# A change to a kernel

A Trainium2 kernel in Tile. Each change is traced through the code before it is run; then its result is given, and at the end why.

## The inputs

From the reference program:

~~~python
D_MODEL = 2048
BATCH = 1
SEQ = 256
DEPTH = 1
CHUNK = 64
N_BRANCH = 4
BRANCH = 512
CONV_W = 3
GLA_HEADS = 4
GLA_DK = 64
GLA_DV = 128
GLA_KEY = GLA_HEADS * GLA_DK
GLA_LOW_RANK = 16
GLA_LOGIT_NORM = 16.0
DIFF_HEADS = 4
DIFF_D = 64
Q_BLOCK = 128
RWKV_HEADS = 8
RWKV_HD = 64
RWKV_DECAY_LORA = 96
RWKV_AAA_LORA = 96
RWKV_MV_LORA = 64
RWKV_GATE_LORA = 256
D_FF = -(-8 * D_MODEL // (3 * 256)) * 256
RMS_EPS = 1e-6
HEAD_EPS = 1e-5
RWKV_GN_EPS = 64e-5
NEG_INF = -1e30
CONV_SIZES = (BRANCH, BRANCH, BRANCH)
GLA_SIZES = (GLA_KEY, GLA_KEY, GLA_HEADS * GLA_DV, BRANCH, GLA_LOW_RANK)
DIFF_SIZES = (DIFF_HEADS * 2 * DIFF_D,) * 3
RWKV_SIZES = (BRANCH, BRANCH, BRANCH, RWKV_DECAY_LORA, RWKV_AAA_LORA, RWKV_GATE_LORA)
GATE_SIZE = N_BRANCH * D_MODEL
TOP_SIZES = (sum(CONV_SIZES), sum(GLA_SIZES), sum(DIFF_SIZES), sum(RWKV_SIZES), GATE_SIZE)
N_IN = sum(TOP_SIZES)
kernel_name = 'hybrid_chunk_causal_gated_merge'
_first_inputs = setup_inputs
~~~

The reference program's inputs, by name, type and shape:

~~~text
x: float32 [1, 256, 2048]
norm_mix_pre: float32 [1, 2048]
w_in: float32 [1, 2048, 14800]
conv_w: float32 [1, 3, 512]
gla_wa2: float32 [1, 16, 256]
gla_ba: float32 [1, 256]
gla_norm: float32 [1, 128]
diff_lq1: float32 [1, 64]
diff_lk1: float32 [1, 64]
diff_lq2: float32 [1, 64]
diff_lk2: float32 [1, 64]
diff_norm: float32 [1, 128]
rw_mu: float32 [1, 1984]
rw_w0: float32 [1, 512]
rw_w2: float32 [1, 96, 512]
rw_a0: float32 [1, 512]
rw_a2: float32 [1, 96, 512]
rw_g2: float32 [1, 256, 512]
rw_kk: float32 [1, 512]
rw_ka: float32 [1, 512]
rw_rk: float32 [1, 512]
rw_lnw: float32 [1, 512]
rw_lnb: float32 [1, 512]
rw_v0: float32 [0, 512]
rw_v1: float32 [0, 512, 64]
rw_v2: float32 [0, 64, 512]
w_branch: float32 [1, 4, 512, 2048]
w_out: float32 [1, 2048, 2048]
norm_mix_post: float32 [1, 2048]
norm_ffn_pre: float32 [1, 2048]
w_gate: float32 [1, 2048, 5632]
w_up: float32 [1, 2048, 5632]
w_down: float32 [1, 5632, 2048]
norm_ffn_post: float32 [1, 2048]
~~~

## The kernel

This version passes the check below. Parts that the changes do not touch are left out, as marked.

~~~python
import math
import numpy as np
import concourse.bass as bass
import concourse.tile as tile
from concourse import mybir
F32 = mybir.dt.float32
F32R = mybir.dt.float32r
I32 = mybir.dt.int32
AF = mybir.ActivationFunctionType
ALU = mybir.AluOpType
AX = mybir.AxisListType
PSUM = bass.MemoryType.PSUM
VCOL = {}
_n = 0
for _k, _w in (("mu", 16), ("w0", 4), ("a0", 4), ("kk", 4), ("ka", 4), ("rk", 4), ("lnw", 4),
               ("lnb", 4), ("conv", 12), ("ba", 2), ("gnorm", 1), ("dnorm", 1), ("pre", 16), ("ffn", 16)):
    VCOL[_k] = (_n, _w)
    _n += _w
NVEC = _n
CCOL = {}
_n = 0
for _k, _w in (("ident", 128), ("bones", 128), ("am", 128), ("reset", 256), ("sel", 32),
# ... lines 23 to 25 left out
NCST = _n
LAMBDA_INIT = 0.8 - 0.6 * math.exp(0.0)
def const_table():
    c = np.zeros((128, NCST), np.float32)
    def put(k, a):
        o, w = CCOL[k]
        c[:, o:o + w] = a.reshape(128, w)
# ... lines 33 to 50 left out
    put("cst", np.tile(np.array([-0.5, 0, 0, 0]), (128, 1)))
    return c
def level_table():
    lev = np.zeros((128, 6, 128), np.float32)
    p = np.arange(128)
    s, t = p[:, None], p[None, :]
    for l in range(6):
        lev[:, l] = (s >> (l + 1) == t >> (l + 1)) & ((s >> l) & 1 == 0) & ((t >> l) & 1 == 1)
    return lev
class Env:
    pass
def rwkv_mixer(e, Zr, Zk, Zv, Zl, wa, g2, out_hi, out_lo):
    tc, nc = e.tc, e.nc
    V, S, G, T = nc.vector, nc.scalar, nc.gpsimd, nc.tensor
    vec, ident = e.vec, e.ident
    def m4(name, shape=(128, 4, 256), dt=F32):
        return e.M.tile(list(shape), dt, tag="m4", name=name)
    def pair(name, shape):
        return [m4(name, shape) for _ in range(2)]
    def vc(k, i, p=128):
        o = VCOL[k][0] + i
        return vec[:p, o:o + 1]
    def vb(k, n):
        o, w = VCOL[k]
        return vec[:, o:o + w].unsqueeze(2).to_broadcast([128, w, n])
    zm = {}
    for q, (n, Z) in enumerate((("l", Zl), ("k", Zk), ("r", Zr), ("v", Zv))):
# ... lines 78 to 109 left out
    C = m4("C")
# ... lines 111 to 113 left out
    G.tensor_tensor(Pm, C, LW, op=ALU.subtract)
    S.activation(Pm, Pm, AF.Exp)
    P = m4("P")
    S.activation(P, C, AF.Exp)
    Pi = m4("Pi")
    S.activation(Pi, C, AF.Exp, scale=-1.0)
    Pc = e.M.tile([128, 4, 4], F32, tag="Pc", name="Pc")
    G.tensor_copy(Pc, P.rearrange("p f (c t) -> p f c t", t=64)[:, :, :, 63])
    KK = m4("KK")
    G.tensor_tensor(KK, zm["k"], vb("kk", 256), op=ALU.mult)
    sq = m4("sq")
    S.activation(sq, KK, AF.Square)
    ps = e.ps()
    rn = e.M.tile([128, 2, 8], F32, tag="rn", name="rn")
# ... lines 128 to 131 left out
    G.tensor_tensor(rn, rn, e.mhalf.unsqueeze(2).to_broadcast([128, 2, 8]), op=ALU.pow)
    RR = m4("RR", (128, 2, 512))
# ... lines 134 to 143 left out
    KP = m4("KP")
# ... lines 145 to 148 left out
    V.tensor_scalar(A, A, 0.5, 0.5, op0=ALU.mult, op1=ALU.add)
    V.tensor_tensor(A, A, KK, op=ALU.mult)
    RK = m4("RK")
    G.tensor_tensor(RK, zm["r"], KP, op=ALU.mult)
    G.tensor_tensor(RK, RK, vb("rk", 256), op=ALU.mult)
    BV = m4("BV")
# ... lines 155 to 158 left out
    QA = pair("QA", (128, 2, 4, 2, 64))
    KB = pair("KB", (128, 2, 4, 2, 64))
# ... lines 161 to 164 left out
        V.tensor_tensor(o3(KB, 0), v3(A), v3(Pi), op=ALU.mult)
        G.tensor_tensor(o3(KB, 1), v3(KP), v3(Pi), op=ALU.mult)
# ... lines 167 to 170 left out
    W = [W2[c // 2][:, c % 2] for c in range(4)]
# ... lines 172 to 183 left out
    AM, KBT = [], []
# ... lines 185 to 200 left out
    ud = e.dram.tile([64, 32, 64], F32, name="ud")
    for c in range(4):
        nc.gpsimd.dma_start(ud[:, 8 * c:8 * c + 8, :], AM[c][0:64, :, 0:64])
    D = m4("D", (64, 32, 32))
    for j in range(2):
        nc.gpsimd.dma_start(D[32 * j:32 * j + 32], ud[32 * j:32 * j + 32, :, 32 * j:32 * j + 32].rearrange("s m t -> m s t"))
    NN = m4("NN", (64, 32, 32))
    tmp = m4("tmp", (64, 32, 32))
    G.memset(NN, 0.0)
    nf = NN.rearrange("p a b -> p (a b)")
    G.memset(nf[:, 0:1024:33], 1.0)
    for k in range(31, 0, -1):
        w = 32 - k
        G.tensor_tensor(tmp[:, 0:k, 0:w], D[:, 0:k, k:k + 1].to_broadcast([64, k, w]),
                        NN[:, k:k + 1, k:32].to_broadcast([64, k, w]), op=ALU.mult)
        G.tensor_tensor(NN[:, 0:k, k:32], NN[:, 0:k, k:32], tmp[:, 0:k, 0:w], op=ALU.add)
    NT = tmp
    V.tensor_copy(NT[0:32], NN[0:32].rearrange("p a b -> p b a"))
    nd = e.dram.tile([64, 32, 32], F32, name="nd")
    td = e.dram.tile([32, 32, 32], F32, name="td")
    nc.gpsimd.dma_start(nd, NN)
    nc.gpsimd.dma_start(td, NT[0:32])
    N2t = pair("N", (64, 16, 64))
    N2 = m4("N2", (32, 32, 32))
    T1 = m4("T1", (32, 32, 32))
    nc.gpsimd.dma_start(N2, nd[32:64].rearrange("m s t -> s m t"))
    nc.gpsimd.dma_start(T1, td.rearrange("m s t -> s m t"))
    for hf in range(2):
        ms = slice(16 * hf, 16 * hf + 16)
        N = N2t[hf]
        G.memset(N[32:64, :, 0:32], 0.0)
        nc.gpsimd.dma_start(N[0:32, :, 0:32], nd[16 * hf:16 * hf + 16].rearrange("m s t -> s m t"))
        nc.gpsimd.dma_start(N[32:64, :, 32:64], nd[32 + 16 * hf:48 + 16 * hf].rearrange("m s t -> s m t"))
        Zt = m4("Zt", (32, 16, 32))
        ps = e.ps()
        for mm in range(16):
            m = hf * 16 + mm
            T.matmul(ps[0:32, mm * 32:(mm + 1) * 32], AM[m // 8][0:32, m % 8, 32:64], T1[:, m, :], start=True, stop=True)
        V.tensor_copy(Zt, ps[0:32].rearrange("p (m x) -> p m x", m=16))
        ps = e.ps()
        for mm in range(16):
            T.matmul(ps[0:32, mm * 32:(mm + 1) * 32], Zt[:, mm, :], N2[:, hf * 16 + mm, :], start=True, stop=True)
        V.tensor_copy(N[0:32, :, 32:64], ps[0:32].rearrange("p (m x) -> p m x", m=16))
    hp = e.tc.high_priority(offset=2 * e.boost)
    hp.__enter__()
    pf = [e.psl(), e.psl()]
    Sb = None
    for c in range(4):
        p1 = e.ps()
        if c > 0:
            for ft in range(4):
                T.matmul(p1[:, ft * 128:(ft + 1) * 128], qa(ft, c), Sb[:, ft, :],
                         start=ft == 0, stop=False, skip_group_check=True)
        for h in range(8):
            T.matmul(p1[0:64, h * 64:(h + 1) * 64], AM[c][64:128, h, 0:64], W[c][64:128, h, :], start=(c == 0 and h == 0),
                     stop=h == 7, skip_group_check=True)
        X = e.M.tile([128, 8, 64], F32, tag="X", name="X", bufs=2)
        V.tensor_copy(X[0:64], p1[0:64].rearrange("p (h v) -> p h v", h=8))
        p2 = e.ps()
        for h in range(8):
            T.matmul(p2[0:64, h * 64:(h + 1) * 64], N2t[c // 2][:, (c % 2) * 8 + h, :], X[0:64, h, :], start=True, stop=True)
        V.tensor_copy(W[c][0:64], p2[0:64].rearrange("p (h v) -> p h v", h=8))
        for h in range(8):
            T.matmul(p1[64:128, h * 64:(h + 1) * 64], AM[c][:, h, 64:128], W[c][:, h, :], start=(c == 0 and h == 0),
                     stop=h == 7, skip_group_check=True)
        if c < 3:
            p3 = e.ps()
            for ft in range(4):
                T.matmul(p3[:, ft * 128:(ft + 1) * 128], KBT[c][:, ft, :], W[c][:, 2 * ft:2 * ft + 2, :].rearrange("p h v -> p (h v)"),
                         start=True, stop=True)
            MP = e.M.tile([128, 4, 128], F32, tag="MP", name="MP", bufs=1)
            G.tensor_tensor(MP, e.bones.unsqueeze(1).to_broadcast([128, 4, 128]), Pc[:, :, c:c + 1].to_broadcast([128, 4, 128]), op=ALU.mult)
            Sn = e.M.tile([128, 4, 128], F32, tag="Sb", name="Sb", bufs=2)
# ... lines 274 to 282 left out
        O = X
        Oq = e.M.tile([128, 8, 64], F32, tag="Oq", name="Oq", bufs=1)
        st = e.M.tile([128, 2, 8], F32, tag="st", name="st", bufs=2)
# ... lines 286 to 288 left out
        V.tensor_reduce(st[r, 0], O[r], axis=AX.X, op=ALU.add)
        V.tensor_scalar(st[r, 0], st[r, 0], 1.0 / 64, None, op0=ALU.mult)
        V.tensor_tensor(O[r], O[r], st[r, 0].unsqueeze(2).to_broadcast([64, 8, 64]), op=ALU.subtract)
        S.activation(Oq[r], O[r], AF.Square)
        V.tensor_reduce(st[r, 1], Oq[r], axis=AX.X, op=ALU.add)
        V.tensor_scalar(st[r, 1], st[r, 1], 1.0 / 64, 64e-5, op0=ALU.mult, op1=ALU.add)
        G.tensor_tensor(st[r, 1], st[r, 1], e.mhalf[64:128].to_broadcast([64, 8]), op=ALU.pow)
        V.tensor_tensor(O[r], O[r], st[r, 1].unsqueeze(2).to_broadcast([64, 8, 64]), op=ALU.mult)
# ... lines 297 to 299 left out
        if c < 3:
            hp = e.tc.high_priority(offset=2 * e.boost)
            hp.__enter__()
    hp.__exit__(None, None, None)
    OF = m4("OF")
# ... lines 305 to 307 left out
    G.tensor_tensor(OF, OF, BV, op=ALU.add)
    G.tensor_tensor(OF, OF, Gt, op=ALU.mult)
    S.copy(out_hi, OF)
    V.tensor_tensor(out_lo, OF, out_hi.bitcast(F32), op=ALU.subtract)
FMAX = 3.4028234663852886e38
def split_out(e, ps, gain, hi, lo):
    e.nc.scalar.activation(hi, ps, AF.Copy, scale=gain)
    e.nc.vector.scalar_tensor_tensor(lo, ps, gain, hi.bitcast(F32), op0=ALU.mult, op1=ALU.subtract)
def head_norm_out(e, po, i, mul, ot, scale4):
    nc = e.nc
    V, S = nc.vector, nc.scalar
    sq = e.T_.tile([128, 512], F32, tag="hsq", name="hsq")
    V.tensor_scalar(sq, po, 2.0 ** 64, -(2.0 ** 64), op0=ALU.min, op1=ALU.max)
    S.activation(sq, sq, AF.Square, scale=2.0 ** -8)
    st = e.T_.tile([128, 4], F32, tag="hst", name="hst", bufs=2)
    ok = e.T_.tile([128, 4], F32, tag="hok", name="hok", bufs=2)
    V.tensor_reduce(st, sq.rearrange("p (h x) -> p h x", h=4), axis=AX.X, op=ALU.add)
    top = FMAX * 2.0 ** -16
    V.tensor_scalar(ok, st, top, None, op0=ALU.is_le)
    V.tensor_scalar(st, st, top, 2.0 ** 16 * scale4 / 128.0, op0=ALU.min, op1=ALU.mult)
    V.tensor_scalar(st, st, scale4 * 1e-5, None, op0=ALU.add)
    e.nc.gpsimd.tensor_tensor(st, st, e.mhalf.to_broadcast([128, 4]), op=ALU.pow)
    V.tensor_tensor(st, st, ok, op=ALU.mult)
    for h in range(4):
        s = slice(h * 128, (h + 1) * 128)
        if mul is not None:
            V.scalar_tensor_tensor(ot[:, i, s], po[:, s], st[:, h:h + 1], mul[:, i, s], op0=ALU.mult, op1=ALU.mult)
        else:
            S.activation(ot[:, i, s], po[:, s], AF.Copy, scale=st[:, h:h + 1])
def to_features(e, ot, gain, hi, lo):
    T = e.nc.tensor
    for fp in range(2):
        ps = e.ps()
        for f in range(2):
            ft = 2 * fp + f
            for i in range(2):
                T.transpose(ps[:, f * 256 + i * 128:f * 256 + i * 128 + 128], ot[:, i, ft * 128:(ft + 1) * 128], e.ident)
        split_out(e, ps, gain, hi[:, 2 * fp:2 * fp + 2].rearrange("p f t -> p (f t)"),
                  lo[:, 2 * fp:2 * fp + 2].rearrange("p f t -> p (f t)"))
def gla_mixer(e, q, k, wl, v, g, wa2, out_hi, out_lo):
    nc = e.nc
    V, S, G, T = nc.vector, nc.scalar, nc.gpsimd, nc.tensor
    def m2(name):
        return e.M.tile([128, 2, 256], F32, tag="m2", name=name)
# ... lines 352 to 359 left out
    S.activation(x, x, AF.Exp, scale=-1.0)
    V.tensor_scalar(h, x, 2.0, None, op0=ALU.add)
    V.reciprocal(h, h)
    V.tensor_tensor(x, x, h, op=ALU.mult)
    V.tensor_tensor(s2, x, x, op=ALU.mult)
# ... lines 365 to 367 left out
    V.scalar_tensor_tensor(x, h, 1.0, x, op0=ALU.add, op1=ALU.mult)
# ... lines 369 to 373 left out
    scd = e.M.tile([128, 2, 2, 2, 128], F32, tag="m4", name="scd")
    scx = e.M.tile([128, 2, 2, 128], F32, tag="m2", name="scx")
    halves = (slice(0, 64), slice(64, 128))
    qk = m2("qk")
    G.tensor_tensor(qk, q, k, op=ALU.mult)
    ps = e.ps()
    dg = e.T_.tile([128, 2, 2, 2], F32, tag="dg", name="dg")
# ... lines 381 to 395 left out
        S.activation(d, d, AF.Exp, scale=-1.0)
        V.tensor_tensor(qe, q, d, op=ALU.mult)
        G.tensor_tensor(ke, k, d, op=ALU.mult)
# ... lines 399 to 412 left out
    V.tensor_tensor(qe, q, eq, op=ALU.mult)
    V.tensor_tensor(ke, k, ek, op=ALU.mult)
# ... lines 415 to 426 left out
    for hh, sl in enumerate(halves):
        for j in range(2):
            T.matmul(ps[:, hh, j * 128:(j + 1) * 128], ke[sl, j, 0:128], qe[sl, j, 128:256], start=True, stop=True)
    S.copy(scx.rearrange("p h j t -> p h (j t)"), ps[:, :, 0:256])
    th = e.M.tile([128, 2, 512], F32, tag="m4", name="th")
    S.activation(th, g, AF.Sigmoid)
    G.tensor_tensor(th, th, g, op=ALU.mult)
    ot = e.M.tile([128, 2, 512], F32, tag="m4", name="ot")
    for i in range(2):
        po = e.ps()
        for hd in range(4):
            hs = slice(hd * 128, (hd + 1) * 128)
            hh, j = hd % 2, hd // 2
            T.matmul(po[:, hs], scd[:, hh, i, j], v[:, i, hs], start=True, stop=i == 0)
            if i == 1:
                T.matmul(po[:, hs], scx[:, hh, j], v[:, 0, hs], start=False, stop=True)
        head_norm_out(e, po, i, th, ot, 1.0)
    o = VCOL["gnorm"][0]
    to_features(e, ot, e.vec[:, o:o + 1], out_hi, out_lo)
def diff_mixer(e, q, k, v, lq, out_hi, out_lo):
    nc = e.nc
    V, S, G, T = nc.vector, nc.scalar, nc.gpsimd, nc.tensor
    lam = e.T_.tile([128, 4], F32, tag="lam", name="lam")
    lp = e.T_.tile([128, 2, 64], F32, tag="lp", name="lp")
    V.tensor_tensor(lp, lq[:, 0:4:2, :], lq[:, 1:4:2, :], op=ALU.mult)
    V.tensor_reduce(lam[:, 0:2], lp, axis=AX.X, op=ALU.add)
    S.activation(lam[:, 0:2], lam[:, 0:2], AF.Exp)
    V.tensor_tensor(lam[:, 2:3], lam[:, 0:1], lam[:, 1:2], op=ALU.subtract)
    V.tensor_scalar(lam[:, 2:3], lam[:, 2:3], LAMBDA_INIT, None, op0=ALU.add)
    ot = e.M.tile([128, 2, 512], F32, tag="m4", name="ot")
    for i in range(2):
        n = 128 * (i + 1)
        p = e.M.tile([128, 8, n], F32, tag="m8" if i else "m4", name="p")
        for hp in range(2):
            ps = e.ps2()
            for m in range(2):
                sl = slice(64 * m, 64 * m + 64)
                for f in range(2):
                    T.matmul(ps[:, m, f * n:(f + 1) * n], q[sl, 2 * hp + f, i * 128:(i + 1) * 128], k[sl, 2 * hp + f, 0:n], start=True, stop=True)
            for f in range(2):
                h = 2 * hp + f
                V.scalar_tensor_tensor(p[:, 2 * h:2 * h + 2], e.dist[:, i, 0:n].unsqueeze(1).to_broadcast([128, 2, n]), 4.0 ** -(h + 1),
                                       ps[:, :, f * n:(f + 1) * n], op0=ALU.mult, op1=ALU.add)
        st = e.T_.tile([128, 8], F32, tag="st8", name="st8", bufs=2)
        V.tensor_reduce(st, p, axis=AX.X, op=ALU.max)
        V.tensor_tensor(p, p, st.unsqueeze(2).to_broadcast([128, 8, n]), op=ALU.subtract)
        S.activation(p, p, AF.Exp)
        sm = e.T_.tile([128, 4, 2], F32, tag="sm8", name="sm8", bufs=2)
        V.tensor_reduce(sm.rearrange("p h m -> p (h m)"), p, axis=AX.X, op=ALU.add)
        V.reciprocal(sm, sm)
        V.tensor_scalar(sm[:, :, 1], sm[:, :, 1], lam[:, 2:3], None, op0=ALU.mult)
        pt = e.M.tile([128, i + 1, 4, 128], F32, tag="m4", name="pt")
        for h in range(4):
            V.tensor_scalar(p[:, 2 * h + 1], p[:, 2 * h + 1], sm[:, h, 1:2], None, op0=ALU.mult)
            V.scalar_tensor_tensor(p[:, 2 * h], p[:, 2 * h], sm[:, h, 0:1], p[:, 2 * h + 1], op0=ALU.mult, op1=ALU.subtract)
        for kt in range(i + 1):
            ps = e.ps()
            for h in range(4):
                T.transpose(ps[:, h * 128:(h + 1) * 128], p[:, 2 * h, kt * 128:(kt + 1) * 128], e.ident)
            S.copy(pt[:, kt].rearrange("p h t -> p (h t)"), ps)
        po = e.ps()
        for h in range(4):
            for kt in range(i + 1):
                T.matmul(po[:, h * 128:(h + 1) * 128], pt[:, kt, h], v[:, kt, h * 128:(h + 1) * 128], start=kt == 0, stop=kt == i)
        head_norm_out(e, po, i, None, ot, 1.0 / (1.0 - LAMBDA_INIT) ** 2)
    o = VCOL["dnorm"][0]
    to_features(e, ot, e.vec[:, o:o + 1], out_hi, out_lo)
def conv_mixer(e, cu, b, rB, y, out_hi, out_lo):
    nc = e.nc
    V, S = nc.vector, nc.scalar
    o = VCOL["conv"][0]
    for ft in range(4):
        w = [e.vec[:, o + 4 * j + ft:o + 4 * j + ft + 1] for j in range(3)]
        V.tensor_scalar(y[:, ft], cu[:, ft, 0:256], w[0], None, op0=ALU.mult)
        V.scalar_tensor_tensor(y[:, ft], cu[:, ft, 1:257], w[1], y[:, ft], op0=ALU.mult, op1=ALU.add)
        V.scalar_tensor_tensor(y[:, ft], cu[:, ft, 2:258], w[2], y[:, ft], op0=ALU.mult, op1=ALU.add)
    for p in range(2):
        V.tensor_tensor(y[:, 2 * p:2 * p + 2], y[:, 2 * p:2 * p + 2], b[p], op=ALU.mult)
        V.tensor_tensor(y[:, 2 * p:2 * p + 2], y[:, 2 * p:2 * p + 2], rB.unsqueeze(1).to_broadcast([128, 2, 256]), op=ALU.mult)
    S.copy(out_hi, y)
    V.tensor_tensor(out_lo, y, out_hi.bitcast(F32), op=ALU.subtract)
COL = {"c0": 0, "c1": 1, "c2": 2, "gqk": 3, "gv": 4, "dq": 6, "dv": 8, "rr": 9, "rk": 10, "rv": 11, "gate": 12}
class Stream:
    def __init__(self, e, ring):
        self.e, self.ring = e, ring
    def chunk(self, ap, w=512, into=None):
        e, nc = self.e, self.e.nc
        with e.tc.high_priority(offset=e.boost):
            raw = self.ring.tile([128, 2, 512], F32, tag="raw", name="raw", bufs=e.nraw)
            nc.sync.dma_start(raw[:, :, :w], ap)
            hi, lo = into or [self.ring.tile([128, 2, 512], F32R, tag=t, name=t, bufs=e.nhi) for t in ("hi", "lo")]
            nc.scalar.copy(hi[:, :, :w], raw[:, :, :w])
            nc.vector.tensor_tensor(lo[:, :, :w], raw[:, :, :w], hi[:, :, :w].bitcast(F32), op=ALU.subtract)
        return hi, lo
def hybrid_kernel(tc, x, xt, w_l, w_in, w_branch, w_out, w_gate, w_up, w_down, post_mix, post_ffn, wa2_d, w2_d, a2_d, g2_d, lq_d,
                  vec_d, cst_d, lev_d, out):
    from contextlib import ExitStack
    nc = tc.nc
    V, S, G, T = nc.vector, nc.scalar, nc.gpsimd, nc.tensor
    e = Env()
    e.tc, e.nc = tc, nc
    e.boost, e.mix, e.nraw, e.nhi = 200000, 100000, 4, 3
    mm = T.matmul
    with ExitStack() as ctx:
        base = ctx.enter_context(tc.tile_pool(name="base", bufs=1))
        ring = ctx.enter_context(tc.tile_pool(name="ring", bufs=1))
        hpool = ctx.enter_context(tc.tile_pool(name="hpool", bufs=1))
        accp = ctx.enter_context(tc.tile_pool(name="accp", bufs=1))
        e.dram = ctx.enter_context(tc.tile_pool(name="dr", bufs=1, space=bass.MemoryType.DRAM))
        mmp = ctx.enter_context(tc.tile_pool(name="mmp", bufs=1, space=PSUM))
        stream = Stream(e, ring)
        def bank():
            return mmp.tile([128, 512], F32, tag="mm", name="mm", bufs=4)
        vec = base.tile([128, NVEC], F32, name="vec")
        e.vec = vec
        half = base.tile([128, 8], F32, name="half")
        e.half = half
        ident = base.tile([128, 128], F32, name="ident")
        e.ident = ident
        e.mhalf = base.tile([128, 1], F32, name="mhalf")
        V.memset(e.mhalf, -0.5)
        S.copy(half[:, 0:1], e.mhalf)
        def vc(k, i):
            o = VCOL[k][0] + i
            return vec[:, o:o + 1]
        def rms(ssum, n, eps):
            V.tensor_scalar(ssum, ssum, 1.0 / n, eps, op0=ALU.mult, op1=ALU.add)
            G.tensor_tensor(ssum, ssum, e.mhalf.to_broadcast(list(ssum.shape)), op=ALU.pow)
        def gemm_tok(w, lhs, nk, banks, pairs=()):
            kc = 0
            while kc < nk // 2:
                run = [kc, kc + 1] if kc in pairs else [kc]
                ch = [stream.chunk(w(c)) for c in run]
                for i in range(2) if len(run) > 1 else (None,):
                    for c, (hi, lo) in zip(run, ch):
                        for k in range(2):
                            kt = 2 * c + k
                            ah, al = lhs(kt)
                            for i_ in range(2) if i is None else (i,):
                                ts = slice(i_ * 128, (i_ + 1) * 128)
                                mm(banks[i_], ah[:, ts], hi[:, k, :], start=kt == 0, stop=False)
                                mm(banks[i_], ah[:, ts], lo[:, k, :], start=False, stop=False)
                                mm(banks[i_], al[:, ts], hi[:, k, :], start=False, stop=kt == nk - 1)
                kc += len(run)
        def columns(w, g):
            return lambda kc: w[kc, g]
        def gemm_feat(src, w, tiles, banks, before=None):
            for kc in range(8):
                if before:
                    before(kc)
                hi, lo = stream.chunk(src(kc), w)
                for k in range(2):
                    kt = 2 * kc + k
                    for j, (o, wd) in enumerate(tiles):
                        ps = banks[j // 2][:wd, (j % 2) * 256:(j % 2) * 256 + 256]
                        first, last = kt == 0 and j % 2 == 0, kt == 15
                        cs = slice(o, o + wd)
                        mm(ps, hi[:, k, cs], hT_hi[:, kt, :], start=first, stop=False, skip_group_check=True)
                        mm(ps, hi[:, k, cs], hT_lo[:, kt, :], start=False, stop=False, skip_group_check=True)
                        mm(ps, lo[:, k, cs], hT_hi[:, kt, :], start=False, stop=last, skip_group_check=True)
        def lhs_h(kt):
            return hT_hi[:, kt, :], hT_lo[:, kt, :]
        hT_hi = hpool.tile([128, 16, 256], F32R, tag="hT_hi", name="hT_hi")
        hT_lo = hpool.tile([128, 16, 256], F32R, tag="hT_lo", name="hT_lo")
        acc = accp.tile([128, 2, 2048], F32, name="acc")
        xr = x.rearrange("(i p) d -> p i d", p=128)
        ones = base.tile([128, 1], F32, name="ones")
        V.memset(ones, 1.0)
        rst = base.tile([128, 2], F32, name="rst")
        rB = base.tile([128, 256], F32, name="rB")
        rB2 = base.tile([128, 256], F32, name="rB2")
        rb2 = lambda t, p=slice(0, 128): t[p].unsqueeze(1).to_broadcast([p.stop - p.start, 2, 256])
        xT = acc.rearrange("p i (k t) -> p (i k) t", t=256)
        KQ = (0, 2, 4, 8, 12, 16)
        def x_piece(q):
            with tc.high_priority(offset=e.boost * (1 if q else 2)):
                if q == 0:
                    nc.sync.dma_start(xT[:, 0:2], xt[:, 0:2])
                    nc.sync.dma_start(vec, vec_d)
                else:
                    nc.sync.dma_start(xT[:, KQ[q]:KQ[q + 1]], xt[:, KQ[q]:KQ[q + 1]])
                for kt in range(KQ[q], KQ[q + 1]):
                    split_out(e, xT[:, kt], vc("pre", kt), hT_hi[:, kt], hT_lo[:, kt])
        def x_norm():
            with tc.high_priority(offset=e.mix):
                sq = [e.M.tile([128, 4, 256], F32, tag="m4", name="sqx") for _ in range(2)]
                for q in range(4):
                    t = sq[min(q, 1)]
                    G.tensor_tensor(t, xT[:, 4 * q:4 * q + 4], xT[:, 4 * q:4 * q + 4], op=ALU.mult)
                    if q:
                        G.tensor_tensor(sq[0], sq[0], t, op=ALU.add)
                for n in (2, 1):
                    G.tensor_tensor(sq[0][:, 0:n], sq[0][:, 0:n], sq[0][:, n:2 * n], op=ALU.add)
                ps = e.ps()
                for i in range(2):
                    mm(ps[:, i:i + 1], sq[0][:, 0, i * 128:(i + 1) * 128], ones, start=True, stop=True)
                V.tensor_copy(rst, ps[:, 0:2])
                V.tensor_scalar(rst, rst, 1.0 / 2048.0, 1e-6, op0=ALU.mult, op1=ALU.add)
                G.tensor_tensor(rst, rst, e.mhalf.to_broadcast([128, 2]), op=ALU.pow)
                ps = e.ps()
                rr = e.M.tile([128, 2, 128], F32, tag="m4", name="rr")
                for i in range(2):
                    V.tensor_copy(rr[:, i], rst[:, i:i + 1].to_broadcast([128, 128]))
                    T.transpose(ps[:, i * 128:(i + 1) * 128], rr[:, i], ident)
                V.tensor_copy(rB, ps[:, 0:256])
                V.tensor_tensor(rB2, rB, rB, op=ALU.mult)
        with ExitStack() as mctx:
            mc = mctx.enter_context(tc.tile_pool(name="mc", bufs=1))
            PB = mctx.enter_context(tc.tile_pool(name="PB", bufs=1))
            mps = mctx.enter_context(tc.tile_pool(name="mps", bufs=1, space=PSUM))
            cst = mc.tile([128, NCST - 128], F32, name="cst")
            def cc(k):
                a, w = CCOL[k]
                return cst[:, a - 128:a - 128 + w]
            e.bones, e.am, e.reset = cc("bones"), cc("am"), cc("reset")
            e.sel = cc("sel").rearrange("p (f h) -> p f h", f=4)
            e.dist = cc("dist").rearrange("p (i t) -> p i t", i=2)
            e.lev = mc.tile([128, 6, 128], mybir.dt.uint8, name="lev")
            wa2 = mc.tile([128, 256], F32, name="wa2")
            glw = mc.tile([128, 256], F32, name="glw")
            lq = mc.tile([128, 4, 64], F32, name="lq")
            e.T_ = mc
            e.ps = lambda: mps.tile([128, 512], F32, tag="ps", name="ps", bufs=2)
            def gt_tile():
                return PB.tile([128, 1032], F32, tag="gt", name="gt", bufs=3)
            def out_pair(tag):
                return [PB.tile([128, 4, 256], F32R, tag=tag, name="oT", bufs=2) for _ in range(2)]
            def gates_and_branch(n, oT, first, done=None):
                for g in range(4):
                    bk = [bank(), bank()]
                    gemm_tok(columns(w_in, COL["gate"] + 4 * n + g), lhs_h, 16, bk)
                    gt = gt_tile()[:, 0:1024].rearrange("p (i n) -> p i n", i=2)
                    with tc.high_priority(offset=e.boost):
                        for i in range(2):
                            S.activation(gt[:, i], bk[i], AF.Sigmoid, scale=rst[:, i:i + 1])
                    bk = [bank(), bank()]
                    gemm_tok(columns(w_branch[n], g), lambda kt: (oT[0][:, kt], oT[1][:, kt]), 4, bk)
                    with tc.high_priority(offset=e.boost):
                        for i in range(2):
                            cs = acc[:, i, g * 512:(g + 1) * 512]
                            if first:
                                V.tensor_tensor(cs, gt[:, i], bk[i], op=ALU.mult)
                            else:
                                V.tensor_tensor(gt[:, i], gt[:, i], bk[i], op=ALU.mult)
                                G.tensor_tensor(cs, cs, gt[:, i], op=ALU.add)
                    if done:
                        done(g)
            two = lambda b: b.rearrange("p (f t) -> p f t", f=2)
            lev32 = gt_tile()[:, 0:768].rearrange("p (l t) -> p l t", l=6)
            oT_rwkv = out_pair("oR")
            with ExitStack() as rctx:
                R = rctx.enter_context(tc.tile_pool(name="R", bufs=1))
                pl = rctx.enter_context(tc.tile_pool(name="pl", bufs=1, space=PSUM))
                e.M = TagPool(R, {"m4": 16})
                e.psl = lambda: pl.tile([128, 512], F32, tag="psl", name="psl", bufs=2)
                Z = {}
                wa = e.M.tile([128, 2, 512], F32, tag="m4", name="wa")
                g2 = e.M.tile([128, 2, 512], F32, tag="m4", name="g2")
                with tc.high_priority(offset=3 * e.boost):
                    idle = e.M.tile([128, 256], F32, tag="m4", name="idle")
# ... lines 687 to 690 left out
                def first_x(kc):
                    if kc in (0, 1, 2, 4, 6):
                        x_piece((0, 1, 2, 4, 6).index(kc))
                    if kc == 7:
                        with tc.high_priority(offset=e.boost):
                            nc.sync.dma_start(ident, cst_d[:, CCOL["ident"][0]:CCOL["ident"][0] + 128])
                def then_tables(q):
                    def f(kc):
                        with tc.high_priority(offset=e.boost):
                            for dst, src in tables.get((q, kc), ()):
                                nc.sync.dma_start(dst, src)
                    return f
                tables = {("k", 1): [(wa[:96, 0], w2_d), (wa[:96, 1], a2_d)], ("k", 4): [(g2, g2_d.rearrange("(j p) n -> p j n", p=128))],
                          ("r", 0): [(cst, cst_d[:, 128:])], ("r", 4): [(wa2[96:112], wa2_d)],
                          ("v", 0): [(lq, lq_d.unsqueeze(0).to_broadcast([128, 4, 64]))], ("v", 4): [(lev32, lev_d)]}
                for q, c0 in (("l", None), ("k", COL["rk"]), ("r", COL["rr"]), ("v", COL["rv"])):
                    z = e.M.tile([128, 4, 257], F32, tag="m4", name="Z")
                    Z[q] = z
                    G.memset(z[:, :, 0:1], 0.0)
                    bk = [bank(), bank()]
                    if q == "l":
                        gemm_feat(lambda kc: w_l[kc], 464,
                                  [(0, 112), (112, 96), (208, 128), (336, 128)], bk, before=first_x)
                        x_norm()
                        o = VCOL["w0"][0]
                        V.tensor_scalar(half, vec[:, o:o + 8], 0.5, None, op0=ALU.mult)
                        V.tensor_tensor(z[:96, 0:2, 1:257], two(bk[0])[:96], rb2(rB, slice(0, 96)), op=ALU.mult)
                        V.tensor_tensor(glw[96:112], bk[0][96:112, 0:256], rB[96:112], op=ALU.mult)
                        V.tensor_tensor(z[:, 2:4, 1:257], two(bk[1]), rb2(rB), op=ALU.mult)
                    else:
                        gemm_feat(columns(w_in, c0), 512, [(128 * j, 128) for j in range(4)], bk, before=then_tables(q))
                        for p in range(2):
                            V.tensor_tensor(z[:, 2 * p:2 * p + 2, 1:257], two(bk[p]), rb2(rB), op=ALU.mult)
                V.tensor_copy(e.lev, lev32)
                with tc.high_priority(offset=e.mix):
                    rwkv_mixer(e, Z["r"], Z["k"], Z["v"], Z["l"], wa, g2, *oT_rwkv)
            oT = out_pair("oA")
            ct = gt_tile()[:, 0:1024].rearrange("p (f t) -> p f t", f=4)
            cu = gt_tile().rearrange("p (f t) -> p f t", f=4)
            G.memset(cu[:, :, 0:2], 0.0)
            bk = [bank(), bank()]
            ctiles = [(128 * j, 128) for j in range(4)]
            gemm_feat(columns(w_in, COL["c1"]), 512, ctiles, bk)
            for p in range(2):
                V.tensor_tensor(ct[:, 2 * p:2 * p + 2], two(bk[p]), rb2(rB2), op=ALU.mult)
            bk = [bank(), bank()]
            gemm_feat(columns(w_in, COL["c2"]), 512, ctiles, bk)
            for p in range(2):
                V.tensor_tensor(cu[:, 2 * p:2 * p + 2, 2:258], ct[:, 2 * p:2 * p + 2], two(bk[p]), op=ALU.mult)
            bk = [bank(), bank()]
            gemm_feat(columns(w_in, COL["c0"]), 512, ctiles, bk)
            conv_mixer(e, cu, [two(b) for b in bk], rB, ct, *oT)
            gates_and_branch(0, oT, True)
            with ExitStack() as sctx:
                P = sctx.enter_context(tc.tile_pool(name="S1", bufs=1))
                p2 = sctx.enter_context(tc.tile_pool(name="p2", bufs=1, space=PSUM))
                e.ps2 = lambda: p2.tile([128, 2, 512], F32, tag="ps2", name="ps2", bufs=1)
                e.M = TagPool(P, {"m4": 5, "m2": 13})
                oT = out_pair("oA")
                q = e.M.tile([128, 2, 256], F32, tag="m2", name="q")
                k = e.M.tile([128, 2, 256], F32, tag="m2", name="k")
                bk = [bank(), bank()]
                gemm_feat(columns(w_in, COL["gqk"]), 512, ctiles, bk)
                V.scalar_tensor_tensor(q, two(bk[0]), 0.125, rb2(rB), op0=ALU.mult, op1=ALU.mult)
                V.tensor_tensor(k, two(bk[1]), rb2(rB), op=ALU.mult)
                vg = []
                for c in range(2):
                    t = e.M.tile([128, 2, 512], F32, tag="m4", name="vg")
                    bk = [bank(), bank()]
                    gemm_tok(columns(w_in, COL["gv"] + c), lhs_h, 16, bk)
                    for i in range(2):
                        S.activation(t[:, i], bk[i], AF.Copy, scale=rst[:, i:i + 1])
                    vg.append(t)
                gla_mixer(e, q, k, glw, vg[0], vg[1], wa2, *oT)
            oT_gla = oT
            gates_and_branch(3, oT_rwkv, False)
            with ExitStack() as sctx:
                P = sctx.enter_context(tc.tile_pool(name="S2", bufs=1))
                p2 = sctx.enter_context(tc.tile_pool(name="p2", bufs=1, space=PSUM))
                e.ps2 = lambda: p2.tile([128, 2, 512], F32, tag="ps2", name="ps2", bufs=1)
                e.M = TagPool(P, {"m4": 6, "m8": 1})
                oT = out_pair("oR")
                qk = []
                for c in range(2):
                    t = e.M.tile([128, 4, 256], F32, tag="m4", name="qk")
                    bk = [bank(), bank()]
                    gemm_feat(columns(w_in, COL["dq"] + c), 512, ctiles, bk)
                    for p in range(2):
                        V.scalar_tensor_tensor(t[:, 2 * p:2 * p + 2], two(bk[p]), 0.125 if c == 0 else 1.0, rb2(rB), op0=ALU.mult, op1=ALU.mult)
                    qk.append(t)
                v = e.M.tile([128, 2, 512], F32, tag="m4", name="v")
                bk = [bank(), bank()]
                gemm_tok(columns(w_in, COL["dv"]), lhs_h, 16, bk)
                for i in range(2):
                    S.activation(v[:, i], bk[i], AF.Copy, scale=rst[:, i:i + 1])
                diff_mixer(e, qk[0], qk[1], v, lq, *oT)
            L = mctx.enter_context(tc.tile_pool(name="L", bufs=1))
            tp = mctx.enter_context(tc.tile_pool(name="tp", bufs=1, space=PSUM))
            mT_hi = L.tile([128, 16, 256], F32R, name="mT_hi")
            mT_lo = L.tile([128, 16, 256], F32R, name="mT_lo")
            xs = L.tile([128, 2, 2048], F32, name="xs")
            gain = L.tile([128, 2048], F32, name="gain")
            mg = L.tile([128, 2, 2048], F32, name="mg")
            sq = L.tile([128, 512], F32, name="sq", bufs=1)
            ssq = L.tile([128, 2, 4], F32, name="ssq")
            s1 = L.tile([128, 2], F32, name="s1")
            s1c = L.tile([128, 2], F32, name="s1c")
            tbank = [lambda: tp.tile([128, 512], F32, tag="tp", name="tp", bufs=2), e.ps]
            def merged(g):
                with tc.high_priority(offset=e.boost):
                    for kp in (2 * g, 2 * g + 1):
                        ps = tbank[kp % 2]().rearrange("p (k t) -> p k t", k=2)
                        for k in range(2):
                            for i in range(2):
                                T.transpose(ps[:, k, i * 128:(i + 1) * 128], acc[:, i, (2 * kp + k) * 128:(2 * kp + k + 1) * 128], ident)
                        hi = mT_hi[:, 2 * kp:2 * kp + 2]
                        S.copy(hi, ps)
                        V.tensor_tensor(mT_lo[:, 2 * kp:2 * kp + 2], ps, hi.bitcast(F32), op=ALU.subtract)
            gates_and_branch(1, oT_gla, False)
            nc.gpsimd.dma_start(xs, xr)
            nc.gpsimd.dma_start(gain, post_mix.unsqueeze(0).to_broadcast([128, 2048]))
            gates_and_branch(2, oT, False, merged)
            for g in range(4):
                bk = [bank(), bank()]
                gemm_tok(columns(w_out, g), lambda kt: (mT_hi[:, kt], mT_lo[:, kt]), 16, bk, (6,) if g == 3 else ())
                cs = slice(g * 512, (g + 1) * 512)
# ... lines 817 to 821 left out
            h2_hi = hpool.tile([128, 16, 256], F32R, tag="hT_hi", name="h2_hi")
            h2_lo = hpool.tile([128, 16, 256], F32R, tag="hT_lo", name="h2_lo")
            def residual(g, i, pool):
                cs = slice(g * 512, (g + 1) * 512)
                if pool:
                    S.activation(x2[:, i, cs], mg[:, i, cs], AF.Copy, scale=s1c[:, i:i + 1])
                    G.tensor_tensor(x2[:, i, cs], x2[:, i, cs], xs[:, i, cs], op=ALU.add)
                else:
                    V.scalar_tensor_tensor(x2[:, i, cs], mg[:, i, cs], (s1c if g else s1)[:, i:i + 1], xs[:, i, cs], op0=ALU.mult, op1=ALU.add)
# ... lines 831 to 855 left out
            r2 = base.tile([128, 2, 2], F32, name="r2")
# ... lines 857 to 862 left out
        with ExitStack() as fctx:
            F = fctx.enter_context(tc.tile_pool(name="F", bufs=1))
            aT = F.tile([128, 44, 256], F32, name="aT")
            gain = F.tile([128, 2048], F32, name="gain2")
            nc.gpsimd.dma_start(gain, post_ffn.unsqueeze(0).to_broadcast([128, 2048]))
            with tc.tile_pool(name="tq", bufs=1, space=PSUM) as tq:
                for g in range(11):
                    bg, bu = [bank(), bank()], [bank(), bank()]
                    lhs2 = lambda kt: (h2_hi[:, kt], h2_lo[:, kt])
                    sg = F.tile([128, 2, 512], F32, tag="sg", name="sg", bufs=2)
# ... lines 873 to 879 left out
                    for kp in range(2):
                        ps = tq.tile([128, 2, 256], F32, tag="tq", name="tq", bufs=4)
# ... lines 882 to 885 left out
            wd = fctx.enter_context(tc.tile_pool(name="wd", bufs=1, space=PSUM))
            fg = F.tile([128, 2, 2048], F32, name="fg")
            sq = F.tile([128, 512], F32, name="sqf", bufs=2)
            ssq = F.tile([128, 2, 4], F32, name="ssqf")
            s1 = F.tile([128, 2], F32, name="s1f")
            for hf in range(2):
                bk = [[(bank() if j == 0 else wd.tile([128, 512], F32, tag="wd", name="wd", bufs=4)) for i in range(2)] for j in range(2)]
                def activations(kc):
                    ah = F.tile([128, 2, 256], F32R, tag="ah", name="ah", bufs=3)
                    al = F.tile([128, 2, 256], F32R, tag="al", name="al", bufs=3)
                    S.copy(ah, aT[:, 2 * kc:2 * kc + 2])
                    V.tensor_tensor(al, aT[:, 2 * kc:2 * kc + 2], ah.bitcast(F32), op=ALU.subtract)
                    return ah, al
                def chunk(kc, j, into=None):
                    return stream.chunk(w_down[kc, 2 * hf + j], 512, into)
                def products(kc, a, ch, j, i):
                    (ah, al), (hi, lo) = a, ch
                    ts = slice(i * 128, (i + 1) * 128)
                    for k in range(2):
                        kt = 2 * kc + k
                        mm(bk[j][i], ah[:, k, ts], hi[:, k, :], start=kt == 0, stop=False)
                        mm(bk[j][i], ah[:, k, ts], lo[:, k, :], start=False, stop=False)
                        mm(bk[j][i], al[:, k, ts], hi[:, k, :], start=False, stop=kt == 43)
# ... lines 909 to 915 left out
                if hf == 1:
                    wide = [hpool.tile([128, 16, 256], F32R, tag=t, name="wl").rearrange("p (c k x) n -> p c k (x n)", c=4, k=2)
# ... lines 918 to 946 left out
class TagPool:
    def __init__(self, pool, bufs):
        self.pool, self.bufs = pool, bufs
    def tile(self, shape, dt, tag, name, bufs=None):
        return self.pool.tile(shape, dt, tag=tag, name=name, bufs=self.bufs.get(tag, bufs or 1))
def vec_table(a):
    v = np.zeros((128, NVEC), np.float32)
    def put(k, x):
        o, w = VCOL[k]
        v[:, o:o + w] = x.reshape(w, 128).T
# ... lines 957 to 968 left out
def chunks(w, n=512):
    k = w.shape[0]
    return w.reshape(k // 256, 2, 128, -1, n).transpose(0, 3, 2, 1, 4)
# ... lines 972 to 984 left out
def kernel(**inputs):
# ... lines 986 to 989 left out
    for name, a in device_inputs({k: np.asarray(v) for k, v in inputs.items()}).items():
        a = np.ascontiguousarray(a)
        arrays[f"in_{name}_dram"] = a
        args.append(nc.dram_tensor(f"in_{name}_dram", a.shape, mybir.dt.from_np(a.dtype), kind="ExternalInput").ap())
    args.append(nc.dram_tensor("out_0_dram", (256, 2048), F32, kind="ExternalOutput").ap())
# ... lines 995 to 999 left out
~~~

## The check

Each version is built for the chip and then run in the instruction-level simulator with its race detector on. The run must end, and the outputs must be finite and agree with the reference within bounds. A version can fail by a data race, a semaphore race, a deadlock, NaN or inf, wrong values, a read of memory that it has not written, or a refusal by the build. The simulator fills memory that was never written with NaN and refuses most reads of bytes that still belong to an earlier tile. Tile gives a tile its slot at its first write; tiles of one tag take their slots in the order in which the code first writes them, while other ready work may be reordered; a deadlock over slots is found when the kernel is built. The race detector takes semaphore waits and drains, with what follows from them, as order. Queue order serves between TensorE's matmuls and transposes, except in the row-tile case below; on another engine it does not order a compute instruction's write after an earlier compute instruction's read, whatever the distance. It also counts as data races, when nothing orders them, two engines on one PSUM bank and 32-partition quadrant, reads included; two matmuls from different row tiles of one tiling mode into one bank and quadrant; and two Pool instructions in which different Q7 cores both read or both write the same 16 partitions, the cores being counted from each operand's start partition. A wait on an engine's compute instruction covers its earlier compute instructions. Most reads of SBUF or PSUM bytes last written under another tensor's name are refused, padding included.

## Change 1, to the kernel above

~~~diff
--- before.py
+++ after.py
@@ -10,6 +10,7 @@
 ALU = mybir.AluOpType
 AX = mybir.AxisListType
 PSUM = bass.MemoryType.PSUM
+SKEW = 64
 VCOL = {}
 _n = 0
 for _k, _w in (("mu", 16), ("w0", 4), ("a0", 4), ("kk", 4), ("ka", 4), ("rk", 4), ("lnw", 4),
@@ -215,7 +216,7 @@
                         NN[:, k:k + 1, k:32].to_broadcast([64, k, w]), op=ALU.mult)
         G.tensor_tensor(NN[:, 0:k, k:32], NN[:, 0:k, k:32], tmp[:, 0:k, 0:w], op=ALU.add)
     NT = tmp
-    V.tensor_copy(NT[0:32], NN[0:32].rearrange("p a b -> p b a"))
+    G.tensor_copy(NT[0:32], NN[0:32].rearrange("p a b -> p b a"))
     nd = e.dram.tile([64, 32, 32], F32, name="nd")
     td = e.dram.tile([32, 32, 32], F32, name="td")
     nc.gpsimd.dma_start(nd, NN)
@@ -226,11 +227,13 @@
     nc.gpsimd.dma_start(N2, nd[32:64].rearrange("m s t -> s m t"))
     nc.gpsimd.dma_start(T1, td.rearrange("m s t -> s m t"))
     for hf in range(2):
-        ms = slice(16 * hf, 16 * hf + 16)
         N = N2t[hf]
         G.memset(N[32:64, :, 0:32], 0.0)
         nc.gpsimd.dma_start(N[0:32, :, 0:32], nd[16 * hf:16 * hf + 16].rearrange("m s t -> s m t"))
         nc.gpsimd.dma_start(N[32:64, :, 32:64], nd[32 + 16 * hf:48 + 16 * hf].rearrange("m s t -> s m t"))
+    yield
+    for hf in range(2):
+        N = N2t[hf]
         Zt = m4("Zt", (32, 16, 32))
         ps = e.ps()
         for mm in range(16):
@@ -241,6 +244,7 @@
         for mm in range(16):
             T.matmul(ps[0:32, mm * 32:(mm + 1) * 32], Zt[:, mm, :], N2[:, hf * 16 + mm, :], start=True, stop=True)
         V.tensor_copy(N[0:32, :, 32:64], ps[0:32].rearrange("p (m x) -> p m x", m=16))
+    yield
     hp = e.tc.high_priority(offset=2 * e.boost)
     hp.__enter__()
     pf = [e.psl(), e.psl()]
@@ -316,7 +320,7 @@
 def head_norm_out(e, po, i, mul, ot, scale4):
     nc = e.nc
     V, S = nc.vector, nc.scalar
-    sq = e.T_.tile([128, 512], F32, tag="hsq", name="hsq")
+    sq = e.M.tile([128, 512], F32, tag="hsq", name="hsq")
     V.tensor_scalar(sq, po, 2.0 ** 64, -(2.0 ** 64), op0=ALU.min, op1=ALU.max)
     S.activation(sq, sq, AF.Square, scale=2.0 ** -8)
     st = e.T_.tile([128, 4], F32, tag="hst", name="hst", bufs=2)
@@ -447,7 +451,7 @@
     nc = e.nc
     V, S, G, T = nc.vector, nc.scalar, nc.gpsimd, nc.tensor
     lam = e.T_.tile([128, 4], F32, tag="lam", name="lam")
-    lp = e.T_.tile([128, 2, 64], F32, tag="lp", name="lp")
+    lp = e.M.tile([128, 2, 64], F32, tag="lp", name="lp")
     V.tensor_tensor(lp, lq[:, 0:4:2, :], lq[:, 1:4:2, :], op=ALU.mult)
     V.tensor_reduce(lam[:, 0:2], lp, axis=AX.X, op=ALU.add)
     S.activation(lam[:, 0:2], lam[:, 0:2], AF.Exp)
@@ -509,12 +513,17 @@
 class Stream:
     def __init__(self, e, ring):
         self.e, self.ring = e, ring
-    def chunk(self, ap, w=512, into=None):
+    def chunk(self, ap, w=512, into=None, skew=0):
         e, nc = self.e, self.e.nc
         with e.tc.high_priority(offset=e.boost):
             raw = self.ring.tile([128, 2, 512], F32, tag="raw", name="raw", bufs=e.nraw)
             nc.sync.dma_start(raw[:, :, :w], ap)
-            hi, lo = into or [self.ring.tile([128, 2, 512], F32R, tag=t, name=t, bufs=e.nhi) for t in ("hi", "lo")]
+            if into:
+                hi, lo = into
+            else:
+                o = skew // 4
+                hi, lo = (self.ring.tile([128, 1152], F32R, tag=t, name=t, bufs=e.nhi)[:, o:o + 1024].rearrange("p (k n) -> p k n", k=2)
+                          for t in ("hi", "lo"))
             nc.scalar.copy(hi[:, :, :w], raw[:, :, :w])
             nc.vector.tensor_tensor(lo[:, :, :w], raw[:, :, :w], hi[:, :, :w].bitcast(F32), op=ALU.subtract)
         return hi, lo
@@ -574,7 +583,7 @@
             for kc in range(8):
                 if before:
                     before(kc)
-                hi, lo = stream.chunk(src(kc), w)
+                hi, lo = stream.chunk(src(kc), w, skew=SKEW)
                 for k in range(2):
                     kt = 2 * kc + k
                     for j, (o, wd) in enumerate(tiles):
@@ -612,11 +621,11 @@
                 sq = [e.M.tile([128, 4, 256], F32, tag="m4", name="sqx") for _ in range(2)]
                 for q in range(4):
                     t = sq[min(q, 1)]
-                    G.tensor_tensor(t, xT[:, 4 * q:4 * q + 4], xT[:, 4 * q:4 * q + 4], op=ALU.mult)
+                    S.activation(t, xT[:, 4 * q:4 * q + 4], AF.Square)
                     if q:
-                        G.tensor_tensor(sq[0], sq[0], t, op=ALU.add)
+                        V.tensor_tensor(sq[0], sq[0], t, op=ALU.add)
                 for n in (2, 1):
-                    G.tensor_tensor(sq[0][:, 0:n], sq[0][:, 0:n], sq[0][:, n:2 * n], op=ALU.add)
+                    V.tensor_tensor(sq[0][:, 0:n], sq[0][:, 0:n], sq[0][:, n:2 * n], op=ALU.add)
                 ps = e.ps()
                 for i in range(2):
                     mm(ps[:, i:i + 1], sq[0][:, 0, i * 128:(i + 1) * 128], ones, start=True, stop=True)
@@ -631,6 +640,7 @@
                 V.tensor_copy(rB, ps[:, 0:256])
                 V.tensor_tensor(rB2, rB, rB, op=ALU.mult)
         with ExitStack() as mctx:
+            PO = mctx.enter_context(tc.tile_pool(name="PO", bufs=1))
             mc = mctx.enter_context(tc.tile_pool(name="mc", bufs=1))
             PB = mctx.enter_context(tc.tile_pool(name="PB", bufs=1))
             mps = mctx.enter_context(tc.tile_pool(name="mps", bufs=1, space=PSUM))
@@ -650,7 +660,7 @@
             def gt_tile():
                 return PB.tile([128, 1032], F32, tag="gt", name="gt", bufs=3)
             def out_pair(tag):
-                return [PB.tile([128, 4, 256], F32R, tag=tag, name="oT", bufs=2) for _ in range(2)]
+                return [PO.tile([128, 4, 256], F32R, tag=tag, name="oT", bufs=2) for _ in range(2)]
             def gates_and_branch(n, oT, first, done=None):
                 for g in range(4):
                     bk = [bank(), bank()]
@@ -723,29 +733,35 @@
                             V.tensor_tensor(z[:, 2 * p:2 * p + 2, 1:257], two(bk[p]), rb2(rB), op=ALU.mult)
                 V.tensor_copy(e.lev, lev32)
                 with tc.high_priority(offset=e.mix):
-                    rwkv_mixer(e, Z["r"], Z["k"], Z["v"], Z["l"], wa, g2, *oT_rwkv)
-            oT = out_pair("oA")
-            ct = gt_tile()[:, 0:1024].rearrange("p (f t) -> p f t", f=4)
-            cu = gt_tile().rearrange("p (f t) -> p f t", f=4)
-            G.memset(cu[:, :, 0:2], 0.0)
-            bk = [bank(), bank()]
-            ctiles = [(128 * j, 128) for j in range(4)]
-            gemm_feat(columns(w_in, COL["c1"]), 512, ctiles, bk)
-            for p in range(2):
-                V.tensor_tensor(ct[:, 2 * p:2 * p + 2], two(bk[p]), rb2(rB2), op=ALU.mult)
-            bk = [bank(), bank()]
-            gemm_feat(columns(w_in, COL["c2"]), 512, ctiles, bk)
-            for p in range(2):
-                V.tensor_tensor(cu[:, 2 * p:2 * p + 2, 2:258], ct[:, 2 * p:2 * p + 2], two(bk[p]), op=ALU.mult)
-            bk = [bank(), bank()]
-            gemm_feat(columns(w_in, COL["c0"]), 512, ctiles, bk)
-            conv_mixer(e, cu, [two(b) for b in bk], rB, ct, *oT)
-            gates_and_branch(0, oT, True)
+                    rwkv = rwkv_mixer(e, Z["r"], Z["k"], Z["v"], Z["l"], wa, g2, *oT_rwkv)
+                    next(rwkv)
+                oT = out_pair("oA")
+                ct = gt_tile()[:, 0:1024].rearrange("p (f t) -> p f t", f=4)
+                cu = gt_tile().rearrange("p (f t) -> p f t", f=4)
+                G.memset(cu[:, :, 0:2], 0.0)
+                bk = [bank(), bank()]
+                ctiles = [(128 * j, 128) for j in range(4)]
+                gemm_feat(columns(w_in, COL["c1"]), 512, ctiles, bk)
+                for p in range(2):
+                    V.tensor_tensor(ct[:, 2 * p:2 * p + 2], two(bk[p]), rb2(rB2), op=ALU.mult)
+                bk = [bank(), bank()]
+                gemm_feat(columns(w_in, COL["c2"]), 512, ctiles, bk)
+                for p in range(2):
+                    V.tensor_tensor(cu[:, 2 * p:2 * p + 2, 2:258], ct[:, 2 * p:2 * p + 2], two(bk[p]), op=ALU.mult)
+                bk = [bank(), bank()]
+                gemm_feat(columns(w_in, COL["c0"]), 512, ctiles, bk)
+                conv_mixer(e, cu, [two(b) for b in bk], rB, ct, *oT)
+                def rwkv_rest(g):
+                    if g == 0:
+                        next(rwkv)
+                        with tc.high_priority(offset=e.mix):
+                            next(rwkv, None)
+                gates_and_branch(0, oT, True, rwkv_rest)
             with ExitStack() as sctx:
                 P = sctx.enter_context(tc.tile_pool(name="S1", bufs=1))
                 p2 = sctx.enter_context(tc.tile_pool(name="p2", bufs=1, space=PSUM))
                 e.ps2 = lambda: p2.tile([128, 2, 512], F32, tag="ps2", name="ps2", bufs=1)
-                e.M = TagPool(P, {"m4": 5, "m2": 13})
+                e.M = TagPool(P, {"m4": 5, "m2": 13, "hsq": 1})
                 oT = out_pair("oA")
                 q = e.M.tile([128, 2, 256], F32, tag="m2", name="q")
                 k = e.M.tile([128, 2, 256], F32, tag="m2", name="k")
@@ -768,7 +784,7 @@
                 P = sctx.enter_context(tc.tile_pool(name="S2", bufs=1))
                 p2 = sctx.enter_context(tc.tile_pool(name="p2", bufs=1, space=PSUM))
                 e.ps2 = lambda: p2.tile([128, 2, 512], F32, tag="ps2", name="ps2", bufs=1)
-                e.M = TagPool(P, {"m4": 6, "m8": 1})
+                e.M = TagPool(P, {"m4": 6, "m8": 1, "hsq": 1, "lp": 1})
                 oT = out_pair("oR")
                 qk = []
                 for c in range(2):
@@ -786,6 +802,7 @@
                 diff_mixer(e, qk[0], qk[1], v, lq, *oT)
             L = mctx.enter_context(tc.tile_pool(name="L", bufs=1))
             tp = mctx.enter_context(tc.tile_pool(name="tp", bufs=1, space=PSUM))
+            L.tile([128, 48], F32, name="pad")
             mT_hi = L.tile([128, 16, 256], F32R, name="mT_hi")
             mT_lo = L.tile([128, 16, 256], F32R, name="mT_lo")
             xs = L.tile([128, 2, 2048], F32, name="xs")
~~~

### Trace

1. Hunks in order.
- `SKEW = 64`, a new constant.
- The transposing copy `NT[0:32]` from `NN[0:32]` moves from VectorE to GpSimd.
- The `hf` loop of `rwkv_mixer` is split; two `yield`s make it a generator.
- `sq` of `head_norm_out` (tag `hsq`) moves from `mc` to `e.M`.
- `lp` moves from `mc` to `e.M`.
- Tiles `hi`/`lo` become `[128, 1152]`, viewed at `o:o + 1024`; `gemm_feat` passes `skew=SKEW`.
- `x_norm`: squares go to ScalarE, adds to VectorE.
- New pool `PO` takes tags `oR`, `oA` from `PB`.
- The conv branch and `gates_and_branch(0, ...)` move inside `rctx`; `rwkv_rest` resumes the generator after `g == 0`.
- `TagPool` maps gain `hsq`, `lp`; `L` gains a tile `pad`.

2. Skewed view. `gemm_feat`: `o = 64 // 4 = 16` elements, columns 16..1040 of 1152, byte offset 64, a multiple of the 4-byte element. `gemm_tok`: `o = 0`, columns 0..1024. After `(k n)` with `k=2`, row `k` starts at `o + 512k`. Is anything read that was not written? The writes cover `hi[:, :, :w]`. With `w = 464` the last tile is `(336, 128)`, ending at 464. With `w = 512` readers take `hi[:, k, cs]` or `hi[:, k, :]`, all within the written 512. The unused margins are never named. The `into` branch returns the passed tiles as before.

3. Space, in bytes per partition. `hi` and `lo` grow from 4096 to 4608, three slots each: +3072 for the whole kernel.
RWKV phase, after the change:
- `ring`: 4×4096 + 6×4608 = 44032
- `hpool` 32768, `accp` 16384
- `base`: `vec` 96×4 = 384, `ident` 512, `rB` and `rB2` 2048, small tiles about 200: about 3200
- `PO`: 4×4096 = 16384; `gt`: 3×4128 = 12384
- `mc`: `cst` at least (128+128+256+32+512)×4 = 4224, `lev` 768, `wa2`, `glw`, `lq` 3072, small tiles about 400: about 8500
- `R`: `m4` is sized by `Z`, 4×257×4 = 4112, padded to 4128, ×16 = 66048; `X` 4096, `MP` 2048, `Sb` 4096, `Oq` 2048, small about 250: about 78600
The sum is about 212250. The Trainium skill, "SBUF — State Buffer", gives about 208 KiB usable. The margin is some hundreds of bytes. Against the passing version, `hsq` (2048) and `lp` (512) leave `mc`, so the net growth in this phase is 3072 − 2560 = 512 bytes. The table widths in lines 23 to 25 are left out, so the sum stays an estimate that fits by a narrow margin.

4. Other phases. S1: 5×4096 + 13×2048 + 2048 = 49152, against 78600 for `R`. S2: 6×4096 + 8192 + 2048 + 512 = 35328. `L`: 16384×4 + 8192 + 2048 + small + `pad` 192 = about 76100, below `R` by about 2500. FFN: 96400 for the outer pools, `aT` 45056, `gain2` 8192, `sg` 8192, `fg` 16384, `sqf` 4096, `ah`/`al` 12288: about 190600, plus tiles in lines left out. The RWKV phase is the peak. `pad` is never written or read, so it takes no part in any access.

5. PSUM banks. `mm` 4, `ps` 2, `psl` 2: 8 banks inside `rctx`. The moved conv code calls only `bank()`; `conv_mixer` and `gates_and_branch` take no `e.ps()` and no `e.M` tile. `p2` (2 banks) opens after `rctx` closes. The count stays 8.

6. GpSimd copy. `G.tensor_copy(NT[0:32], NN[0:32].rearrange("p a b -> p b a"))`: both operands are SBUF, fp32, the permutation is in free dims only. Its Pool neighbours are the last loop trip, `k = 1`: write `tmp[:, 0:1, 0:31]`, then add into `NN[:, 0:1, 1:32]`. Do different Q7 cores meet on the same 16 partitions? `NN`, `tmp` and `D` start at partition 0, and so do both operands of the copy; cores 0 and 1 hold partitions 0–15 and 16–31 in every one of them. The copy reads `NN` after the add and overwrites `tmp` after its read; both are accesses to named tiles, for which Tile emits the waits. `dma_start(td, NT[0:32])` reads exactly the 32 partitions written.

7. `x_norm`. q=0: `t = sq[0]`, Square of `xT[:, 0:4]`. q=1, 2, 3: `t = sq[1]`, ScalarE writes, VectorE adds into `sq[0]`; the next ScalarE write of `sq[1]` follows VectorE's read as a tracked cross-engine dependency. n=2 folds rows 2:4 onto 0:2, n=1 folds row 1 onto 0. The in-place ranges are identical or disjoint, and all inputs start at partition 0. Square carries a 1 ULP budget in the Trainium skill, "ScalarE: Activation LUTs". `xT` aliases `acc`; the first overwrite, `V.tensor_tensor(cs, gt[:, i], bk[i], ...)`, is on the same tile and depends on `rst`, which follows every read in `x_norm`.

8. Generator order. First `next` runs up to the loads of `N`, `N2`, `T1`. `done(g)` is called at the end of each `g`; for `g == 0` the second `next` traces the `Zt` products and the third runs to the end, `next(rwkv, None)` absorbing the stop. g = 1, 2, 3 do nothing. `e.M` is still the `R` pool, and `R`, `pl` are open, since the call sits inside `rctx`. `hp.__enter__()` and its exits lie wholly after the second `yield`, inside one `with`. `oT_rwkv` is written there and, outside the mixer, first read in `gates_and_branch(3, oT_rwkv, False)`, later in the trace.

9. Loop split. The memset of `N[32:64, :, 0:32]` and two DMAs fill three blocks of each `N`; the fourth, `N[0:32, :, 32:64]`, is written in the second loop before the `p2` matmuls read `N2t`. In `m4` order, `N2t[1]` is now first written before the first `Zt`. Live then: both `N`, `N2`, `T1`, `Zt`, as at `hf = 1` before, when the same set was held. The peak does not rise above the earlier one. The removed `ms` is unused in the printed body of both loops.

10. Slot cycles? Tag `gt`, three slots: `lev32` (released by the copy to `e.lev`), `cu`, `ct`, then one `gt` per g; none is held by RWKV code. Tag `mm`: banks are released by evacuations that depend on `rst`, `rB`, `gt`, never on the resumed part. Tag `ps`: only RWKV uses it in this span, in its old order. Tag `oA`: the conv pair is released by `gates_and_branch(0)` before the GLA pair is written. `oR`: the diff pair follows `gates_and_branch(3)`. No tile waits on an instruction traced after its own first write.

11. `hsq` and `lp`. `sq` is fully written by `V.tensor_scalar(sq, po, ...)` before Square reads it; `lp` by `V.tensor_tensor(lp, ...)` before the reduce. Each call runs inside `sctx`, where `e.M` is S1 or S2, one slot, i = 0 released before i = 1. Lines of `gla_mixer` are partly left out and are not assumed.

12. Weighing. No race, unwritten read or slot cycle follows from the printed lines. The nearest fault is a refusal for space: about 212250 bytes of about 208 KiB, net +512, offset by moving `hsq` and `lp` out of `mc`. The riskiest new access is the matmul read of the skewed `hi[:, k, cs]`, closed by `nc.scalar.copy(hi[:, :, :w], raw[:, :, :w])` through the same view. The version is expected to pass, with a space refusal as the main alternative.

Verdict before the run: it passes the check (chance of passing: 77 in 100).

### Result

The version deadlocked.

~~~text
DeadlockException: Deadlock detected!
Tile MP_2632 (needed by I-2633, InstTensorTensor from kernel.py::276) is waiting for a slot of tag 'MP' (without tag= or offset=, a tile's tag is its name) of pool 'R' (bufs=1); all of that tag's slots are held by MP_2575.
Tile Zt_2465 (needed by I-2483, InstTensorCopy from kernel.py::242) is waiting for a slot of tag 'm4' of pool 'R' (bufs=16); all of that tag's slots are held by AM_1354, AM_1367, AM_1380, AM_1393, BV_1309, Gt_1210, KBT_1406, KBT_1407, N2_1513, N_1511, N_1512, QA_1316, QA_1317, T1_1514, W_1328, W_1329.
Tile mm_3740 (needed by I-3748, InstMatmult from kernel.py::576) is waiting for a slot of tag 'mm' (without tag= or offset=, a tile's tag is its name) of pool 'mmp' (bufs=4); all of that tag's slots are held by mm_3346, mm_3347, mm_3591, mm_3592.
Tile hi_3798 (needed by I-3800, InstTensorCopy from kernel.py::527) is waiting for a slot of tag 'hi' (without tag= or offset=, a tile's tag is its name) of pool 'ring' (bufs=3); all of that tag's slots are held by hi_3744, hi_3762, hi_3780.
Tile raw_3868 (needed by I-3869, InstDMACopy from kernel.py::520) is waiting for a slot of tag 'raw' (without tag= or offset=, a tile's tag is its name) of pool 'ring' (bufs=4); all of that tag's slots are held by raw_3796, raw_3814, raw_3832, raw_3850.
If the tiles on a line above must be live at the same time, raise bufs= for their tag or give some of them another tag.
  line 1012, in kernel: with tile.TileContext(nc, schedule_with_timeline_sim=True) as tc:
~~~

## Trying a fix

`Zt_2465` is the `hf = 0` tile: its copy is I-2483, after 16 matmuls. The `m4` line lists sixteen holders, `T1_1514` and both `N_1511` and `N_1512` among them. Step 9 compares this with the old `hf = 1`, where the same sixteen stood. There the last matmuls on `T1` came before the copy into `Zt`, so `T1` gave up its slot; at the old `hf = 0` the second `N` was unwritten. The split loop writes both `N` first, while `T1` still owes `hf = 1` its matmuls, whose `ps` comes after one that needs this `Zt`. The `MP`, `mm`, `hi` and `raw` lines follow from the stalled `R` pool. `Zt` needs a slot outside `m4`: tag `X` has two of 2048 bytes, idle until the chunk loop. This keeps both early loads; a 17th `m4` would not fit.

~~~diff
--- before.py
+++ after.py
@@ -235,5 +235,5 @@
     for hf in range(2):
         N = N2t[hf]
-        Zt = m4("Zt", (32, 16, 32))
+        Zt = e.M.tile([32, 16, 32], F32, tag="X", name="Zt", bufs=2)
         ps = e.ps()
         for mm in range(16):
~~~

Each `Zt` is 16·32·4 = 2048 bytes, the size of an `X` slot, so the pool does not grow. The two `Zt` take the two slots before any `X`; each is released by its own 16 matmuls, which need no `X`, so no cycle arises. `m4` then peaks at the sixteen already granted. The printed reads of `X` cover rows written first, apart from left-out lines. The remaining risk is a race or another stall that this deadlock hid. Chance of passing: 80 in 100.

The patched version passed the check.

The run confirms that the stall is gone and that no second fault lay behind it for the check; the patched version was not run on a chip. The patch cures the fault and keeps both early `N` loads. It gives up the independence of tag `X`: its first two tiles now wait for the `Zt` tiles to be released. Writing the second `N` back in the second loop would restore the old order of first writes in `m4`, without its early load; that variant was not run.

## Why change 1 failed

The deciding rule comes from the check's text: a tile takes its slot at its first write, and within a tag first writes keep code order. A slot comes back only after its tile's last use, so a cycle closes when every slot of a tag is held and none can come back before a later tile of that tag is written.

Before the change the first `Zt` met 15 holders of `m4`. The second `N` and the second `Zt` then needed two slots, which the first `Zt` and `T1` gave up.

On a chip. The build stops while the instructions are being ordered, so no program exists and nothing reaches a chip.

The trace in hindsight. Step 9 went wrong: "Live then: both `N`, `N2`, `T1`, `Zt`, as at `hf = 1` before, when the same set was held." The old code never held all of these together, so the split adds one live tile, and the step's next claim, "The peak does not rise above the earlier one", is false too. No count against `{"m4": 16}` was tried; the allocations of `AM`, `KBT`, `W2` and `Gt` are left out, but the rise by one is printed.

Step 10 skipped `m4`, and its last sentence is false: `Zt` waits on later readers of `T1`. Its claim that `mm` never depends on the resumed part does not fit the stuck `mm_3740`. In step 3, `vec` has 92 columns, 368 bytes; the 384 given there holds as that size padded to 32 bytes, not as 96 columns. The space refusal feared in step 12 did not occur: the patched version keeps the same pool sizes.

To carry over. When a change moves a tile's first write earlier or its last use later, list every tile of that tag live at each later first write and count them against `bufs`. Take each tile's release from its last use in the old and in the new order, including the slots of other tags that this use needs.
